# A change to a kernel

A Trainium2 kernel in Tile. Each change is traced through the code before it is run; then its result is given, and at the end why.

## The inputs

From the reference program:

~~~python
D_MODEL = 1024
BATCH = 1
SEQ = 1024
DEPTH = 1
ATT_GROUPS = ((128, 1), (512, 4), (2048, 16))
ATT_HEADS_PER_GROUP = 8
ATT_HEAD_DIM = 64
N_ATT_HEADS = len(ATT_GROUPS) * ATT_HEADS_PER_GROUP
ATT_QKV = N_ATT_HEADS * ATT_HEAD_DIM
ATT_WIDTH = ATT_HEADS_PER_GROUP * ATT_HEAD_DIM
ALIBI_MAX_EXP = 8.0
NEG_INF = -1e30
HGRN_EXPAND = 128
HGRN_HEADS = D_MODEL // HGRN_EXPAND
HGRN_KEY = HGRN_EXPAND
HGRN_VAL = D_MODEL // HGRN_HEADS
HGRN_FDIM = HGRN_HEADS * HGRN_KEY
HGRN_WIDTH = HGRN_HEADS * HGRN_VAL
HGRN_CHUNK = 64
D_FF = ((8 * D_MODEL + 3 * 256 - 1) // (3 * 256)) * 256
DEEPNORM_ALPHA = (2.0 * DEPTH) ** 0.25
DEEPNORM_BETA = (8.0 * DEPTH) ** -0.25
LN_EPS = 1e-5
RMS_EPS = 1e-6
IN_SPLITS = (ATT_QKV, ATT_QKV, ATT_QKV,
             HGRN_FDIM, HGRN_FDIM, HGRN_FDIM,
             HGRN_WIDTH, HGRN_WIDTH,
             D_MODEL, D_MODEL)
IN_COL_SCALE = (1.0, 1.0, DEEPNORM_BETA, 1.0, 1.0, 1.0, DEEPNORM_BETA, 1.0, 1.0, 1.0)
def setup_inputs(seed: int = 0) -> dict:
    key = jax.random.key(seed)
    ks = jax.random.split(key, 20)
    f32 = jnp.float32
    def nrm(k, shape, scale):
        return jax.random.normal(k, shape, f32) * scale
    x = nrm(ks[0], (BATCH, SEQ, D_MODEL), 1.0)
    ln_in_g = 1.0 + nrm(ks[1], (D_MODEL,), 0.02)
    ln_in_b = nrm(ks[2], (D_MODEL,), 0.02)
    piece_keys = jax.random.split(ks[3], len(IN_SPLITS))
    w_in = jnp.concatenate(
        [nrm(pk, (DEPTH, D_MODEL, c), (D_MODEL ** -0.5) * sc)
         for pk, c, sc in zip(piece_keys, IN_SPLITS, IN_COL_SCALE)], axis=-1)
    hgrn_lb = nrm(ks[4], (2, DEPTH + 1, HGRN_FDIM), 0.1)
    hgrn_norm_g = 1.0 + nrm(ks[5], (DEPTH, HGRN_VAL), 0.02)
    w_att_up = nrm(ks[6], (DEPTH, ATT_WIDTH, D_MODEL), ATT_WIDTH ** -0.5)
    w_hgrn_up = nrm(ks[7], (DEPTH, HGRN_WIDTH, D_MODEL), HGRN_WIDTH ** -0.5)
    w_o = nrm(ks[8], (DEPTH, D_MODEL, D_MODEL), (D_MODEL ** -0.5) * DEEPNORM_BETA)
    ln1_g = 1.0 + nrm(ks[9], (DEPTH, D_MODEL), 0.02)
    ln1_b = nrm(ks[10], (DEPTH, D_MODEL), 0.02)
    w_ffn_in = nrm(ks[11], (DEPTH, D_MODEL, 2 * D_FF), (D_MODEL ** -0.5) * DEEPNORM_BETA)
    w_ffn_out = nrm(ks[12], (DEPTH, D_FF, D_MODEL), (D_FF ** -0.5) * DEEPNORM_BETA)
    ln2_g = 1.0 + nrm(ks[13], (DEPTH, D_MODEL), 0.02)
    ln2_b = nrm(ks[14], (DEPTH, D_MODEL), 0.02)
    return {"x": x, "ln_in_g": ln_in_g, "ln_in_b": ln_in_b, "w_in": w_in,
            "hgrn_lb": hgrn_lb, "hgrn_norm_g": hgrn_norm_g,
            "w_att_up": w_att_up, "w_hgrn_up": w_hgrn_up, "w_o": w_o,
            "ln1_g": ln1_g, "ln1_b": ln1_b, "w_ffn_in": w_ffn_in, "w_ffn_out": w_ffn_out,
            "ln2_g": ln2_g, "ln2_b": ln2_b}
def setup_inputs(seed=0):
    import zlib
    import numpy as np
    out = dict(_drawn_inputs(seed))
    spreads = {}
    factors = {'hgrn_lb': 8.0,
     'hgrn_norm_g': 23.431,
     'ln1_g': 7.75,
     'ln1_b': 7.914,
     'ln2_g': 20.715,
     'ln2_b': 21.707,
     'w_att_up': 4.952}
    for name, (base, spread) in spreads.items():
        noise = np.random.default_rng([zlib.crc32(name.encode()), seed]).standard_normal(out[name].shape)
        drawn = base * np.exp(spread * noise) if base else spread * noise
        out[name] = __import__('jax').numpy.asarray(drawn.astype(out[name].dtype))
    for name, factor in factors.items():
        out[name] = (out[name] * factor).astype(out[name].dtype)
    return out
~~~

## The kernel

This version passes the check below. Parts that the changes do not touch are left out, as marked.

~~~python
import math
from contextlib import ExitStack
import numpy as np
import concourse.bass as bass
import concourse.tile as tile
from concourse import mybir
from concourse._compat import with_exitstack
F32 = mybir.dt.float32
F32R = mybir.dt.float32r
I32 = mybir.dt.int32
AF = mybir.ActivationFunctionType
OP = mybir.AluOpType
# ... lines 13 to 15 left out
D = 1024
T = 1024
KT = D // 128
HALF = 512
# ... lines 20 to 32 left out
def make_tables():
# ... lines 34 to 36 left out
    for tau in range(4):
# ... lines 38 to 40 left out
        parts.append(t)
    i, u = p // 32, p % 32
    m = np.zeros((128, 8, 4, 2), np.float32)
    for tt in range(8):
        tok = (128 * tt - 64 + p) % T
        m[p, tt, tok % 4, tok // 512] = 1.0
    parts.append(m.reshape(128, 64))
    c = np.arange(256)
    rel = 64 + p[:, None] - c[None]
    parts.append(np.where(np.abs(rel) <= 64, -np.abs(rel), NEG).astype(np.float32))
    c = np.arange(192)
    for h in range(2):
        s = 128 * h + 4 * u + i
        rel = s[:, None] - (c[None] + 64 * h)
        parts.append(np.where(np.abs(rel) <= 64, -4 * np.abs(rel), NEG).astype(np.float32))
    c = np.arange(128)
    for h in range(2):
        e, il = i // 2, i % 2
        rel = 32 * h + u[:, None] - (c % 64)[None]
        same = il[:, None] == (c // 64)[None]
        parts.append(np.where(same, -16 * np.abs(rel), NEG).astype(np.float32))
    half = p // 64
    parts.append(((p[:, None] <= p[None]) | (half[:, None] > half[None])).astype(np.float32))
    parts.append(((p % 64)[:, None] >= np.arange(64)[None]).astype(np.float32))
# ... lines 65 to 68 left out
class Block:
    evac_ahead = 1000
    def __init__(self, ctx, tc, x, ln_in_g, ln_in_b, w_in, hgrn_lb, hgrn_norm_g, w_att_up, w_hgrn_up,
# ... lines 72 to 76 left out
        self.wa, self.wr, self.wo = w_att_up[0], w_hgrn_up[0], w_o[0]
# ... lines 78 to 82 left out
        self.psum = ctx.enter_context(tc.tile_pool(name="psum", bufs=1, space=PSUM))
        self.cst = ctx.enter_context(tc.tile_pool(name="cst", bufs=1))
        self.tiny = ctx.enter_context(tc.tile_pool(name="tiny", bufs=1))
# ... lines 86 to 88 left out
        dram = ctx.enter_context(tc.tile_pool(name="dram", bufs=1, space=DRAM))
# ... lines 90 to 97 left out
        self.ahs_d = scratch("ahs", 8)
# ... lines 99 to 115 left out
    def consts(self):
# ... lines 117 to 119 left out
        def rest():
            nc.scalar.dma_start(tb[:, 128:192], self.tabs[:, 640:704])
            nc.scalar.dma_start(tb[:, 192:384], self.tabs[:, 1600:TABW])
        self.rest = rest
# ... lines 124 to 136 left out
    def columns(self, pool):
# ... lines 138 to 141 left out
        for k, names in enumerate(((("in", 0), ("in", 1)), (("1", 0), ("1", 1), self.lbw, self.ng))):
            rows, r = pool.tile([64, 128], F32, name=f"vrows{k}"), 0
            for z in names:
                src, n = (self.ln[z[0]][z[1]], 8) if isinstance(z, tuple) else (z, 32 if z is self.lbw else 1)
                nc.scalar.dma_start(rows[r:r + n, :], bass.AP(tensor=src.tensor, offset=src.offset,
                                                              ap=[[128, n], [1, 128]]))
                r += n
            parts.append((rows, r))
            yield
        for k, (rows, r) in enumerate(parts):
            ps = self.ps_sd()
            nc.tensor.transpose(ps[:, :r], rows[:r, :], self.ident[:r, :r])
# ... lines 154 to 158 left out
            yield
    def vec_bcast(self, pool, src, name):
        t = pool.tile([128, D], F32, name=name)
        self.nc.scalar.dma_start(t, bass.AP(tensor=src.tensor, offset=src.offset, ap=[[0, 128], [1, D]]))
        return t
    def stats(self, pool, y, tag):
        nc = self.nc
        st = self.tiny.tile([128, 2, 6], F32, name=f"bn{tag}", tag="bnst", bufs=3)
        for j in range(2):
            nc.vector.bn_stats(st[:, j, :], y[:, HALF * j:HALF * (j + 1)])
        mv = self.tiny.tile([128, 4], F32, name=f"mv{tag}", tag="bnmv", bufs=3)
        self.rstd(mv, st)
        return mv
    def rstd(self, mv, st):
        nc = self.nc
        nc.vector.bn_aggr(mv[:, 0:2], st)
        nc.vector.tensor_scalar(mv[:, 2:3], mv[:, 1:2], LN_EPS, None, op0=OP.add)
        nc.gpsimd.tensor_tensor(mv[:, 2:3], mv[:, 2:3], self.mhalf[:, 0:1], OP.pow)
    def split(self, hi, lo, src, eng_hi="act", eng_lo="pool", key=None):
        nc = self.nc
        ins = nc.scalar.copy(hi, src) if eng_hi == "act" else nc.vector.tensor_copy(hi, src)
        if key == "x":
            self.ordered("xhi", ins)
        elif key == "w":
            last = self.gates.pop(0)
            if last:
                self.behind(ins, last)
            key = None
        self.cast = ins.ins.name
        e = nc.gpsimd if eng_lo == "pool" else nc.vector
        ins = e.tensor_sub(lo, src, hi.bitcast(F32))
        if key:
            self.ordered(key, ins)
        return ins
# ... lines 193 to 212 left out
    def weights(self, w, r0, nk, c0, pool=None, bufs=2):
        nc, wp = self.nc, pool or self.wp
        raw = self.wraw.tile([128, nk, 128], F32, name="w_raw", tag="wraw", bufs=bufs)
        nc.sync.dma_start(raw, w[r0:r0 + 128 * nk, c0:c0 + 128].rearrange("(k p) c -> p k c", p=128))
        out = []
        for k0 in range(0, nk, 4):
            hi, lo = self.granules(pool)
            self.split(hi, lo, raw[:, k0:k0 + 4, :])
            out += [(hi[:, k, :], lo[:, k, :]) for k in range(4)]
        return out
    def mm3(self, ps, whi, wlo, xhi, xlo, first, last, **kw):
# ... lines 224 to 226 left out
        self.product = nc.tensor.matmul(ps, wlo, xhi, start=False, stop=last, **kw).ins.name
    def project(self, w, nk, c0, xhi, xlo, evac):
        self.project_many([(w, nk, c0, evac, self.weights(w, 0, nk, c0))], xhi, xlo)
    def project_many(self, jobs, xhi, xlo):
        for h in range(2):
            s = slice(HALF * h, HALF * (h + 1))
            for _, nk, _, evac, ws in jobs:
                ps = self.ps_pj()
                for k, (hi, lo) in enumerate(ws):
                    self.mm3(ps, hi, lo, xhi[:, k, s], xlo[:, k, s], k == 0, k == nk - 1)
                with self.tc.high_priority(offset=self.evac_ahead):
                    evac(h, ps)
# ... lines 239 to 249 left out
        self.xb[n] = [self.xp.tile([128, 4, HALF], F32R, name=f"x{n}{z}", tag=f"x{n}{z}", bufs=1) for z in ("hi", "lo")]
    def phase0(self, pool, work):
# ... lines 252 to 256 left out
        w21 = [self.half("v21") for _ in range(4)]
# ... lines 258 to 263 left out
        def load(n=1):
            for _ in range(n):
                tt = len(xs)
                xs.append(pool.tile([128, D], F32, name="xt", tag="xt", bufs=7))
                for h in range(2 if tt == 0 else 1):
                    s = slice(HALF * h, HALF * (h + 1)) if tt == 0 else slice(0, D)
                    self.queued(xs[tt][:, s], self.x[128 * tt:128 * (tt + 1), s])
        def stats(tt):
            st = self.tiny.tile([128, 2, 6], F32, name="bn0", tag="bnst", bufs=3)
            for j in range(2):
                dve(nc.vector.bn_stats(st[:, j, :], xs[tt][:, HALF * j:HALF * (j + 1)]))
            mv = self.mv0[:, tt, :]
            dve(nc.vector.bn_aggr(mv[:, 0:2], st))
# ... lines 277 to 282 left out
        def turn(tt, q, ks=range(4)):
# ... lines 284 to 299 left out
        def hi(name, k, src, b=None):
            z = self.xb[name][0][:, k, :]
            return act(z, src[k], AF.Copy if b is None else AF.Identity, **({} if b is None else {"bias": b}))
        def lo(name, k, src, b=None):
# ... lines 304 to 307 left out
        def run(n=1):
            for _ in range(n):
                next(work)
        cols = self.columns(pool)
        load(4)
        next(cols)
        run()
        load(2)
        run()
        load()
        run()
        stats(0)
        next(cols)
        next(cols)
        for tt in range(4):
# ... lines 323 to 344 left out
        load()
        for tt in range(4):
# ... lines 347 to 352 left out
        self.rest()
        strict = False
        for tt in range(4, 8):
# ... lines 356 to 381 left out
        diff = self.tiny.tile([128, 4], F32, name="diff", tag="bnmv", bufs=3)
        nc.gpsimd.tensor_sub(diff, self.col["bin"][:, 4:8], self.col["bin"][:, 0:4])
        run(2)
        self.forms("t3")
        for k in range(4):
            hi("t3", k, w11, diff[:, k:k + 1])
            last = lo("t3", k, w11, diff[:, k:k + 1])
        run(2)
        self.forms("b22")
        for k in range(4):
            hi("b22", k, w22, bias[1][k])
            lo("b22", k, w22, bias[1][k])
        run()
        for k in range(4):
            self.behind(nc.gpsimd.tensor_sub(w21[k], w21[k], z2[k]), last.ins.name)
        self.forms("t4")
        for k in range(4):
            hi("t4", k, w21)
            lo("t4", k, w21)
        for _ in cols:
            pass
    def residual(self, pool, vecs):
# ... lines 404 to 418 stand in the diff
            return ps
        if g == 1 and kind != "q":
            return ps.rearrange("p (s r) -> p r s", r=4)
        return ps.rearrange("p (u i r) -> p r i u", i=4, r=4)
    @staticmethod
    def order_dst(t, g, kind):
        if g == 0:
            return t
        if g == 1 and kind != "q":
            return t.rearrange("p (r s) -> p r s", r=4)
        return t.rearrange("p (r i u) -> p r i u", r=4, i=4)
    def plain(self, dst, g=0, kind="v"):
        nc = self.nc
        def evac(l, ps, add):
            t = self.evh()
            o, s = self.order_dst(t, g, kind), self.order_src(ps, g, kind)
            if add is None:
                nc.scalar.copy(o, s)
            else:
                self.left(nc.vector.tensor_tensor(o, self.order_src(add, g, kind), s, OP.add))
            nc.sync.dma_start(dst[:, HALF * l:HALF * (l + 1)], t)
        return evac
    def tanhs(self, dst):
        nc = self.nc
        def evac(l, ps, add):
# ... lines 444 to 448 left out
        return evac
    def silu2(self, dst):
        nc = self.nc
        def evac(l, ps, add):
# ... lines 453 to 459 left out
        return evac
    def tiles(self):
        out, units = [], []
        for i in range(4):
            for h in (2 * i, 2 * i + 1):
                d = self.hg_d[h]
                for n, col, f in (("t0", HF, self.tanhs), ("t1", HB, self.tanhs), ("q", HQ, self.silu2),
                                  ("v", HI, self.plain), ("g", HG, self.silu2)):
                    out.append((col + 128 * h, f(d[n])))
                units.append((len(out), h, self.hgrn_pre, self.hgrn_side))
            for g in (1, 2, 0):
                for kind, off in (("q", AQ), ("k", AK), ("v", AV)):
                    out.append((off + 512 * g + 128 * i, self.plain(self.at_d[i][kind, g], g, kind)))
                if g == 2:
                    units.append((len(out), i, self.att_pre, self.att_far))
            units.append((len(out), i, self.near_pre, self.att_near))
        for i in range(16):
            out.append((GA + 128 * i, self.tanhs(self.tg_d[i])))
        return out, units
    ORDER = (1, 2, 6, 5, 7, 3, 4)
    def leave(self, pair, p, ps, s, keep, k1, k5):
        (_, f), (_, h) = pair
        with self.tc.high_priority(offset=self.evac_ahead):
            if p in (1, 6):
                s["u"] = keep(ps, k1)
            elif p == 5:
                s["m5"] = keep(ps, k5)
# ... lines 487 to 502 left out
    def stream(self, tiles, pool):
        nc, tc = self.nc, self.tc
        self.cols = [c for c, _ in tiles]
# ... lines 506 to 509 left out
        after = {6: "a11", 7: "a21", 3: "a12", 4: "a22"}
        A, first = [{}, {}], {}
        for g in range(2):
            A[g]["a11"] = self.block(0, g, "a11")
        yield
        for g in range(2):
            first[g, 1] = self.block(1, g, "a11", pool)
        for g in range(2):
            A[g]["a12"] = self.block(0, g, "a12")
        yield
        for b in ("a21", "a22"):
            for g in range(2):
                A[g][b] = self.block(0, g, b)
        yield
        state = [[{}, {}], [{}, {}]]
        ready = {}
        def early(n):
            return tc.high_priority(offset=self.evac_ahead if n > 1 else 0)
        def sums(i):
# ... lines 529 to 531 left out
            a = A[g]
            with early(n):
                if p == 6:
                    a["s1"] = self.blk.tile([128, 4, 128], F32, name="ws1", tag=f"s1{g}", bufs=1)
                    self.behind(nc.vector.tensor_add(a["s1"], a["a21"], a["a22"]))
                    nc.vector.tensor_sub(a["a11"], a["s1"], a["a11"])
                    nc.gpsimd.tensor_sub(a["a21"], a["a22"], a["a11"])
                    a["s3"], a["s2"] = a["a21"], a["a11"]
                elif p == 3:
                    self.behind(nc.vector.tensor_sub(a["a12"], a["a12"], a["s2"]))
                    a["s4"] = a["a12"]
        def prep(i):
# ... lines 544 to 546 left out
            if n == 1 and p == 2:
                first[g, 2] = self.block(1, g, "a12", pool)
            with early(n):
                ready[i] = self.granules()
                self.split(*ready[i], first[g, p] if n == 1 and p < 3 else A[g][self.PRODUCTS[p][0]],
                           key="w" if i < 4 else None)
            if p in after and 4 * n + 4 < len(tiles):
                A[g][after[p]] = self.block(n + 1, g, after[p])
# ... lines 555 to 558 left out
        def keep(ps, tag):
            t = self.ws.tile([128, HALF], F32, name="wkeep", tag=tag, bufs=1)
            nc.scalar.copy(t, ps)
            return t
        for i in range(3):
            prep(i)
        yield
        for i, (n, g, p) in enumerate(seq):
# ... lines 567 to 581 left out
            self.leave(tiles[4 * n + 2 * g:4 * n + 2 * g + 2], p, ps, s, keep,
                       f"k{5 if (n, p) == (1, 1) else 1}{g}", f"k5{g}")
            yield 4 * n + 2 * g + 2 if p == 4 else 0
    def slot(self, n, name, shape=(T,), dt=F32):
# ... lines 586 to 618 left out
    def att_bias(self, j, g):
        c0, c1 = ((0, 256), (256, 640), (640, 896))[g]
        n, two = c1 - c0, [self.half("bias") for _ in range(2 if g == 1 else 1)]
# ... lines 622 to 632 left out
    FAR = [(s, 128, s, 0) for s in (2, 3, 4, 5, 8)] + [(2, 640, 5, 640), (3, 640, 8, 640), (4, 640, 9, 0)]
# ... lines 634 to 636 left out
    def att_far(self, j, qk):
# ... lines 638 to 644 left out
        tiles = {n: self.slot(n, "pf") for n in (2, 3, 4, 5, 8)}
        tiles[9] = self.smt.tile([128, 256], F32, name="pf", tag="pf", bufs=1)
# ... lines 647 to 650 left out
        def P2(r, hd):
            s1, _, s, o = self.FAR[2 * r + hd]
# ... lines 653 to 655 left out
        yield 2
        for r in range(4):
            pss = [self.ps_sd() for _ in range(2)]
# ... lines 659 to 666 left out
            if r % 2:
                yield 2
        v1, v2 = self.fetch(0, "v1", d["v", 1], True), self.fetch(1, "v2", d["v", 2])
        k2 = k2.rearrange("p (h r i m) -> p r i h m", h=2, r=4, i=4)
        for b in range(2):
            pss = [self.ps_sd().rearrange("p (t c) -> p t c", t=4) for _ in range(2)]
# ... lines 673 to 686 left out
        for r in range(4):
            for hd in range(2):
                s1, _, s2, _ = self.FAR[2 * r + hd]
                for h in range(2):
                    c = 2 * r + h
                    if s1 == s2:
# ... lines 693 to 703 left out
        yield 2
        V1 = self.turned(v1.rearrange("p (k d) -> p k d", k=8), lambda kt: v1[:, 128 * kt:128 * kt + 128])
        self.turned(V2, lambda kt: V2[:, kt, :])
        yield 2
# ... lines 708 to 723 left out
        yield 1
        turn1(2)
        turn2(0)
        yield 1
# ... lines 728 to 731 left out
        yield 2
# ... lines 733 to 756 left out
        yield -1
    def to_rows0(self, perm, src):
# ... lines 759 to 765 left out
        for n, name in enumerate(("N12r", "L12r")):
# ... lines 767 to 770 left out
            out.append(self.att_small(name))
# ... lines 772 to 776 left out
    def att_near(self, j, pre):
# ... lines 778 to 782 left out
        yield 1
        P = []
        def rows(tt, hd):
# ... lines 786 to 789 left out
        for b in range(4):
            pss = [self.ps_sd().rearrange("p (t c) -> p t c", t=2) for _ in range(2)]
            P.append(self.slot((3, 4, 5, 8)[b], "p0", (2, 2, 256)))
# ... lines 793 to 815 left out
            for hd in range(2):
                for tt in (2 * b, 2 * b + 1):
                    for p, z in rows(tt, hd):
                        nc.scalar.activation(z, z, AF.Exp, bias=N0[p, hd, tt:tt + 1], scale=QSCALE,
                                             accum_out=L0[p, hd, tt:tt + 1])
            if b % 2:
                yield 2
# ... lines 823 to 836 left out
        yield 2
        kw = dict(skip_group_check=True)
        def tile(tt, hd):
            return P[tt // 2][:, hd, tt % 2, :]
        for b in range(4):
# ... lines 842 to 848 left out
            if b % 2:
                yield b
# ... lines 851 to 862 left out
        for kt in range(8):
            c = 128 * (kt % 4)
            todo.append((kt, O[kt // 4], c + (64 if kt == 0 else 0), c + 128, kt, 192 if kt == 0 else 128))
            t = kt + 1
            todo.append((kt, O[t % 8 // 4], 128 * (t % 4), 128 * (t % 4) + (64 if t == 8 else 128), t % 8, 0))
# ... lines 868 to 882 left out
        yield -1
# ... lines 884 to 914 left out
    def hgrn_dir(self, h, d, st):
        nc = self.nc
        ga, gb, gna = (z[:, d, h:h + 1] for z in (self.ga, self.gb, self.gna))
        t3 = st[f"t{d}"].rearrange("p (c i) -> p c i", i=128)
        q3 = st["q"].rearrange("p (c i) -> p c i", i=128)
        A = st["fa"][:, HALF * d:HALF * d + HALF].rearrange("p (c i) -> p c i", i=64)
        B = self.slot(7 + d, "fb", (8, 66))
        if d == 0:
            nc.gpsimd.memset(A[:, :, 0:1], 0.0)
            nc.gpsimd.memset(B[:, :, 65:66], 0.0)
            nc.scalar.activation(A[:, :, 1:64], t3[:, :, 65:128], AF.Identity, bias=gb, scale=ga)
            nc.scalar.activation(B[:, :, 0:65], t3[:, :, 0:65], AF.Identity, bias=gb, scale=ga)
        else:
            nc.gpsimd.memset(A[:, :, 63:64], 0.0)
            nc.gpsimd.memset(B[:, :, 0:1], 0.0)
            nc.scalar.activation(A[:, :, 0:63], t3[:, :, 0:63], AF.Identity, bias=gb, scale=ga)
# ... lines 931 to 936 left out
        scan(A, 64, d == 1)
# ... lines 938 to 943 left out
        yield
        for c in (slice(0, 4), slice(4, 8)):
            nc.vector.reciprocal(qd[:, c, far], A[:, c])
# ... lines 947 to 949 left out
        nc.vector.scalar_tensor_tensor(qd[:, :, far], q3[:, :, far], CQ, A, op0=OP.mult, op1=OP.mult)
        nc.vector.scalar_tensor_tensor(qd[:, :, near], q3[:, :, near], CQ, qd[:, :, near], op0=OP.mult, op1=OP.mult)
        st["qd", d], st["ki", d] = qd, t3
        dec = st["dec", d] = self.smt.tile([128, 3, 8], F32, name="dec", tag="dec", bufs=4)
        nc.gpsimd.tensor_copy(dec[:, 0, :], A[:, :, 63 if d == 0 else 0])
        nc.gpsimd.tensor_copy(dec[:, 1, :], B[:, :, 0 if d == 0 else 65])
        nc.gpsimd.tensor_mul(dec[:, 2, :], dec[:, 0, :], dec[:, 1, :])
    def hgrn_keys(self, st, d):
        nc, out = self.nc, []
        for b in (0, 1) if d == 0 else (1, 0):
            pt, kT = self.ps_sd(), self.half3("hkT")
            for k in range(4):
                nc.tensor.transpose(pt[:, 128 * k:128 * (k + 1)], st["ki", d][:, 4 * b + k, :], self.ident)
            nc.scalar.copy(kT, pt.rearrange("p (k c) -> p k c", k=4))
            out.append(kT)
        return out
    def hgrn_states(self, st, d, kT, vT):
        nc, dec = self.nc, st["dec", d]
# ... lines 968 to 970 left out
        for b in range(2):
            ps = self.ps_sd().rearrange("p (k c) -> p k c", k=4)
            part = [(jj, c, cs[4 * b + jj + 1]) for jj, c in enumerate(cs[4 * b:4 * b + 4]) if c != cs[-1]]
            for jj, c, _ in part:
# ... lines 975 to 989 left out
    def hgrn_scores(self, st, b):
        nc = self.nc
        px = self.ps_sd().rearrange("p (k c) -> p k c", k=4)
        py = self.ps_sd()[:, :256].rearrange("p (k c) -> p k c", k=4)
        N_, F_ = slice(0, 64), slice(64, 128)
        for jj in range(4):
            c = 4 * b + jj
            kf, qf, kb, qb = (st[n, d][:, c, :] for d in range(2) for n in ("ki", "qd"))
# ... lines 998 to 1010 left out
    def hgrn_out(self, st, b, am, vT, S):
        nc = self.nc
        po = self.ps_sd().rearrange("p (k c) -> p k c", k=4)
        for jj in range(4):
            c = 4 * b + jj
            terms = [(am[:, jj, :], vT[:, c, :])]
            if c > 0:
                terms.append((st["qd", 0][:, c, :], S[0][:, c, :]))
            if c < 7:
                terms.append((st["qd", 1][:, c, :], S[1][:, c, :]))
# ... lines 1021 to 1023 left out
        sq, on = self.half3("hsq"), self.half3("hon")
# ... lines 1025 to 1030 left out
    def hgrn_side(self, h, st):
        nc = self.nc
        v = self.fetch(5, "hv", self.hg_d[h]["v"])
        st["fa"] = self.slot(6, "fa")
        for d in range(2):
            for _ in self.hgrn_dir(h, d, st):
                yield 1
            if d == 0:
                yield 1
        sg = self.fetch(8, "hg", self.hg_d[h]["g"])
        yield 1
        vT = self.turned(v.rearrange("p (k d) -> p k d", k=8), lambda c: v[:, 128 * c:128 * c + 128])
        k0 = self.hgrn_keys(st, 0)
        yield 3
        S = {0: self.hgrn_states(st, 0, k0, vT)}
        k1 = self.hgrn_keys(st, 1)
        yield 3
        S[1] = self.hgrn_states(st, 1, k1, vT)
        yield 3
        am = [self.hgrn_scores(st, b) for b in range(2)]
        yield -2
        on = [self.hgrn_out(st, b, am[b], vT, S) for b in range(2)]
        yield 2
# ... lines 1054 to 1060 left out
    def pool(self, name, side="left"):
        return self.tc.tile_pool(name=name, bufs=1, side=side, reuse_waits="tile")
    def load_split(self, pool, src, hi, lo):
        raw = pool.tile([128, T], F32, name="st_raw", tag="st", bufs=4)
        self.nc.sync.dma_start(raw, src)
        self.split(hi, lo, raw)
    def phase1(self):
        tiles, units = self.tiles()
        blkpool, wspool, xpool = (self.pool(n, "right") for n in ("blk", "ws1", "xT"))
        self.blk, self.ws, self.xp = (z.__enter__() for z in (blkpool, wspool, xpool))
# ... lines 1071 to 1074 left out
        self.sm = self.evp = side.enter_context(self.pool("sm"))
        self.smt = side.enter_context(self.pool("smt"))
        self.pad(self.smt, SMT_PAD)
        self.cst1 = side.enter_context(self.pool("cst1"))
# ... lines 1079 to 1082 left out
        self.slp = side.enter_context(self.pool("slp"))
        there, wait, pre, now, late, free = 0, 0, None, None, -4, True
        for k in work:
            there = k or there
            if now:
                wait -= 1
                if wait <= 0:
                    w = next(now, None)
                    if w is None:
                        now = None
                    free = free or w is None or w < 0
                    wait = abs(w or 0)
            if units and there >= units[0][0]:
                n, i, fetch, rest = units[0]
                if free and pre is None:
                    pre = fetch(i)
                if now is None:
                    now, wait, free = rest(i, pre), 1, False
                    pre, units = None, units[1:]
            elif not units and not now:
                if late < 0:
                    pass
                elif late == 0:
                    side.close()
                    self.attp, self.stp, resp = (self.pool(z) for z in ("attp", "stp", "resp"))
                    ap, self.sp, self.evp = (z.__enter__() for z in (self.attp, self.stp, resp))
                    self.ap = ap
                    self.ah, self.al = (ap.tile([128, 4, T], F32R, name=f"att_{z}", tag=z, bufs=1) for z in ("hi", "lo"))
                elif late % 6 == 4 and late <= 22:
                    i = late // 6
                    self.load_split(self.sp, self.att_d[i], self.ah[:, i, :], self.al[:, i, :])
                late += 1
# ... lines 1115 to 1127 stand in the diff
            self.wrpool = self.pool("wr", "right")
            self.wraw = self.wrpool.__enter__()
            self.wspool = self.pool("ws", "right")
            self.ws = self.wspool.__enter__()
            self.rawpool = self.pool("rawp", "right")
            self.rawp = self.rawpool.__enter__()
            self.recp = self.pool("recp")
            rp = self.recp.__enter__()
            self.rh, self.rl = (rp.tile([128, KT, T], F32R, name=n) for n in ("rec_hi", "rec_lo"))
            mpool = self.pool("mp", "right")
            mp = mpool.__enter__()
            m0 = [self.rawp.tile([128, 2, HALF], F32, name=f"mT0{k}", tag="fraw", bufs=4) for k in range(4)]
            m1 = mp.tile([128, KT, HALF], F32, name="mT1")
            def mrow(k, h):
                return m1[:, k, :] if h else m0[k // 2][:, k % 2, :]
            sp = self.sp
            def tgate(i):
                t = sp.tile([128, T], F32, name="tg", tag="st", bufs=4)
                nc.sync.dma_start(t, self.tg_d[i])
                return t
            for d in range(8):
                t = tgate(d)
                def evac(h, ps, d=d, t=t):
                    s = slice(HALF * h, HALF * (h + 1))
                    nc.vector.scalar_tensor_tensor(mrow(d, h), t[:, s], 1.0, ps, op0=OP.add, op1=OP.mult)
                self.load_split(sp, self.rec_d[d], self.rh[:, d, :], self.rl[:, d, :])
                self.project(self.wa, 4, 128 * d, self.ah, self.al, evac)
# ... lines 1155 to 1179 stand in the diff
            raws = []
            def follow():
                mpool.__exit__(None, None, None)
                self.ffn_pools()
                self.again = {n: self.ffn_again(n) for n in ("b22", "t3")}
            def rest(t, y):
                with self.tc.high_priority(offset=2 * self.evac_ahead if t == 7 else 0):
                    mv = self.stats(yp, y, "1")
                    if t == 7:
                        nc.vector.tensor_scalar(y[:, 0:HALF], y[:, 0:HALF], mv[:, 0:1], mv[:, 2:3], op0=OP.subtract,
                                                op1=OP.mult)
                        self.normalise(yp, y[:, HALF:D], y[:, HALF:D], mv)
                    else:
                        self.normalise(yp, y, y, mv)
                    self.h1_blocks(yp, t, y, w11, last=t >= 3, then=follow if t == 7 else None)
                nc.scalar.dma_start(self.n1_d[t], y)
            for t in range(8):
                ms = []
                for k0 in (0, 4):
                    mh, ml = self.granules()
                    tk = slice(128 * (t % 4), 128 * (t % 4) + 128)
                    if t < 4:
                        for k in (0, 2):
                            self.split(mh[:, k:k + 2, :], ml[:, k:k + 2, :], m0[(k0 + k) // 2][:, :, tk],
                                       eng_lo="dve" if t == 0 and k0 else "pool")
                    else:
                        self.split(mh, ml, m1[:, k0:k0 + 4, tk])
                    ms += [(mh[:, k, :], ml[:, k, :]) for k in range(4)]
                y = yp.tile([128, D], F32, name="y1", tag="y1", bufs=2)
                nc.sync.dma_start(y, self.ahs_d[t])
                def half(hh, y=y, ms=ms, t=t):
                    ps = self.ps_pj()
                    for k, (mh, ml) in enumerate(ms):
                        whi, wlo = (z[:, k, :] for z in wo[hh])
                        self.mm3(ps, mh, ml, whi, wlo, k == 0, k == KT - 1)
# ... lines 1215 to 1221 left out
                if t == 1:
                    second[0](1)
                    rest(0, second[1])
                half(1)
                if t in (5, 6):
                    raws.append(self.ffn_raws(t - 5))
                if t == 6:
                    raws.append(self.ffn_raws(2, self.wraw, "wraw", 2))
                if t == 7:
                    self.first_groups = [self.wino_project(raws[f], lambda *a, f=f: self.first_evac[f](*a), 1 + f)
                                         for f in range(3)]
                    for g in self.first_groups:
                        next(g)
                rest(t, y)
    PRODUCTS = {5: ("s1", "t1"), 1: ("a11", "b11"), 2: ("a12", "b21"), 6: ("s2", "t2"), 3: ("s4", "b22"),
                7: ("s3", "t3"), 4: ("a22", "t4")}
    def h1_blocks(self, pool, t, y, w11, last=False, then=None):
# ... lines 1239 to 1241 left out
        def put(name, v):
            hi, lo = self.xb[name]
            self.split(hi[:, :, c], lo[:, :, c], v,
                       eng_lo="dve" if last else "pool")
# ... lines 1246 to 1269 left out
            nc.vector.scalar_tensor_tensor(t1[:, k, :], ps[k], gc[:, k:k + 1], w11[k][:, c], op0=OP.mult,
                                           op1=OP.subtract)
        b22 = scaled(1, self.transposed(y, 1), (0, 1, 2, 3) if t < 7 else (0, 2))
        put("t1", t1)
        nc.vector.tensor_sub(t2, b22, t1)
        put("t2", t2)
        later(0, "b22", b22)
        t3 = tmp()
        for k in range(4):
            nc.vector.scalar_tensor_tensor(t3[:, k, :], t2[:, k, :], bc[:, k:k + 1], w11[k][:, c], op0=OP.subtract,
                                           op1=OP.subtract)
        later(1, "t3", t3)
        if then:
            then()
        t4 = tmp()
        hi, lo = (z[:, :, c].bitcast(F32) for z in self.xb["b21"])
        nc.vector.tensor_sub(t4, hi, t2)
        nc.vector.tensor_add(t4, t4, lo)
        later(2, "t4", t4)
    def wino_a(self, A, name):
        nc = self.nc
        how = {"s1": ("a21", "a22", OP.add, nc.vector), "s2": ("s1", "a11", OP.subtract, nc.vector),
               "s3": ("a11", "a21", OP.subtract, nc.gpsimd), "s4": ("a12", "s2", OP.subtract, nc.vector)}
        if name not in A:
            a, b, op, e = how[name]
            A[name] = o = A["sum"]()
            e.tensor_tensor(o, A[a], A[b], op)
        return A[name]
    def wino_project(self, raws, evac, ahead=0):
        nc = self.nc
        A = {"sum": lambda: self.ws.tile([128, 4, 128], F32, name="wsum", tag="wsum", bufs=3)}
        for i, r in enumerate(raws):
            for j in range(2):
                A[f"a{i + 1}{j + 1}"] = r[:, 4 * j:4 * j + 4, :]
        banks = {}
        def product(n, bank, first):
            a, b = self.PRODUCTS[n]
            hi, lo = self.granules()
            self.split(hi, lo, self.wino_a(A, a))
            xhi, xlo = self.xb[b]
            if first:
                banks[bank] = self.ps_pj() if ahead > 1 and bank != 2 or not ahead and bank == 2 else self.ps_sd()
            ps = banks[bank]
            for k in range(4):
                self.mm3(ps, hi[:, k, :], lo[:, k, :], xhi[:, k, :], xlo[:, k, :], first and k == 0, k == 3,
                         skip_group_check=True)
            return ps
        def keep(ps, pool=None, tag="wkeep", bufs=3):
            with self.tc.high_priority(offset=self.evac_ahead):
                t = (pool or self.ws).tile([128, D if pool else HALF], F32, name="wkeep", tag=tag, bufs=bufs)[:, :HALF]
                nc.scalar.copy(t, ps)
            return t
        def out(i, l, ps, add):
            with self.tc.high_priority(offset=self.evac_ahead):
                evac(i, l, ps, add)
        if not ahead:
            m5 = keep(product(5, 2, True))
            yield
        m1 = keep(product(1, 1, True))
        c11 = product(2, 3, True)
        if ahead:
            yield
# ... lines 1332 to 1338 stand in the diff
        out(0, 1, product(3, 2, False), u2)
        out(1, 1, product(7, 1, False), m5)
        yield
        out(1, 0, product(4, 1, False), None)
    def ffn_raws(self, f, pool=None, tag="fraw", bufs=4, after=None):
        out = []
        for c in (128 * f, D_FF + 128 * f):
            r = (pool or self.rawp).tile([128, KT, 128], F32, name="f_raw", tag=tag, bufs=bufs)
            ins = self.nc.sync.dma_start(r, self.wfi[:, c:c + 128].rearrange("(k p) c -> p k c", p=128))
            if after:
                self.behind(ins, after)
            out.append(r)
        return out
    def ffn_pools(self):
        self.abpool, self.fgpool = (self.pool(n, "right") for n in ("abp", "fg"))
        self.abp, self.fg = (z.__enter__() for z in (self.abpool, self.fgpool))
    def ffn_again(self, n):
        out = []
        for k in (0, 2):
            r = self.fg.tile([128, 2, HALF], F32, name="t_raw", tag="fgh" if k else "fgl", bufs=2)
            out.append((k, r, self.nc.sync.dma_start(r, self.td[("b22", "t3", "t4").index(n)][:, k:k + 2, :]).ins.name))
        return out
    def ffn_in(self):
        nc, fg = self.nc, self.fg
# ... lines 1363 to 1369 stand in the diff
            self.xb["t4"] = [hb.tile([128, 4, HALF], F32R, name=f"xt4{z}") for z in ("hi", "lo")]
            acts = [None] * NF
            def evac_of(f):
                c = acts[f] = fp.tile([128, T], F32, name="fc", tag="fc", bufs=4)
                th = fp.tile([128, T], F32, name="fth", tag="fth", bufs=2)
                def gate(s):
                    nc.scalar.activation(th[:, s], c[:, s], AF.Tanh, scale=0.5)
                    nc.vector.scalar_tensor_tensor(th[:, s], th[:, s], 1.0, c[:, s], op0=OP.add, op1=OP.mult)
                def evac(i, l, ps, add):
                    s = slice(HALF * l, HALF * (l + 1))
                    if i == 0:
                        nc.vector.tensor_add(c[:, s], add, ps)
                        if l or f > 2:
                            gate(s)
                        return
                    if not l and f < 3:
                        gate(s)
                    u = ps
                    if add is not None:
                        u = add
                        nc.vector.tensor_add(u, u, ps)
                    nc.vector.scalar_tensor_tensor(c[:, s], th[:, s], 0.5, u, op0=OP.mult, op1=OP.mult)
                    if l == 0 or f % 2:
                        nc.sync.dma_start(self.gd[4 if l else 1 + f % 2][:, f // 2], c[:, s])
                return evac
            def sums(f):
                a11, a21, a12, a22 = (acts[f - 1 + i][:, HALF * l:HALF * (l + 1)] for i in range(2) for l in range(2))
                t = fg.tile([128, T], F32, name="fs", tag="fgl", bufs=2)
                s4 = fg.tile([128, T], F32, name="fs4", tag="fgh", bufs=2)[:, 0:HALF]
                s1, s2 = (t[:, HALF * i:HALF * (i + 1)] for i in range(2))
                nc.vector.tensor_add(s1, a21, a22)
                nc.vector.tensor_sub(a21, a11, a21)
                nc.vector.tensor_sub(s2, s1, a11)
                nc.vector.tensor_sub(s4, a12, s2)
                for p, z in ((5, s1), (6, s2), (7, a21), (3, s4)):
                    nc.sync.dma_start(self.gd[p][:, f // 2], z)
            def vecs(v):
                t = self.abp.tile([128, D], F32, name="ab", tag="ab", bufs=2)
                nc.scalar.dma_start(t, bass.AP(tensor=v.tensor, offset=v.offset, ap=[[0, 128], [1, D]]))
                ab.append(t)
            self.first_evac = [evac_of(f) for f in range(3)]
            b22_load = self.again["b22"][1][2]
            for n in ("b22", "t3", "t4"):
                hi, lo = self.xb[n]
                for k, r, _ in self.again[n] if n in self.again else self.ffn_again(n):
# ... lines 1415 to 1427 stand in the diff
                if f % 2 == 0:
                    sums(f - 1)
                next(grp)
                held = grp
                if f == 3:
                    for v in self.ln["1"]:
                        vecs(v)
                if 5 <= f < 21 and f % 2:
                    t = f // 2 - 2
                    n = fp.tile([128, D], F32, name="res", tag="fc", bufs=4)
                    nc.sync.dma_start(n, self.n1_d[t])
                    nc.vector.scalar_tensor_tensor(n, n, ALPHA, ab[0], op0=OP.mult, op1=OP.mult)
                    nc.vector.scalar_tensor_tensor(n, ab[1], ALPHA, n, op0=OP.mult, op1=OP.add)
                    nc.scalar.dma_start(self.ahs_d[t], n)
            self.first_rows = []
            for f in range(6):
                p, tag, n = (self.rawp, "fraw", 4) if f < 4 else (self.abp, "ab", 2)
                r = p.tile([128, D], F32, name="w_rows", tag=tag, bufs=n)
                nc.sync.dma_start(r, self.wfo[256 * f:256 * f + 128, :])
                self.first_rows.append(r)
            next(held, None)
            sums(NF - 1)
        for z in (self.fpool, self.fgpool, self.h1p, self.attp):
            z.__exit__(None, None, None)
    def ffn_out(self):
        nc, NP = self.nc, NF // 2
        with ExitStack() as es:
            fob = es.enter_context(self.pool("fob"))
            def place(z, f, dt=F32):
                return fob.tile([128, HALF], dt, name=f"w{z}_{f}", tag=f"w{z}_{f}", bufs=1)
            EARLY = len(self.first_rows)
            W = {(z, f): place(z, f) for z in ("11", "21", "12", "22") for f in range(NP) if z[0] == "2" or f >= EARLY}
            for f, t in enumerate(self.first_rows):
                W["11", f], W["12", f] = t[:, 0:HALF], t[:, HALF:D]
            Y = [fob.tile([128, D], F32, name=f"y{t}") for t in range(8)]
            bn = [fob.tile([128, 2, 6], F32, name=f"st{t}") for t in range(8)]
            g2, b2 = (fob.tile([128, D], F32, name=n) for n in ("g2", "b2"))
            def load(z, f):
                i, k = int(z[0]) - 1, int(z[1]) - 1
                r = 128 * (2 * f + i)
                self.queued(W[z, f], self.wfo[r:r + 128, HALF * k:HALF * (k + 1)])
# ... lines 1469 to 1479 left out
            for n, z in enumerate(order):
                todo.setdefault(n + NP - EARLY if z[0] != "last" or z[1] < EARLY else 5 * NP + z[1], []).append(z)
            def acts(p, f):
                while len(raws) < 3 and pairs:
                    q, k, m = pairs.pop(0)
                    n = min(2, NP - k)
                    raws[q, k] = (self.wraw, self.wraw, self.abp)[m].tile(
# ... lines 1487 to 1492 left out
            def pair(src):
                n = src.shape[1]
                hi, lo = (self.ws.tile([128, HALF], F32R, name=f"g{tag}", tag=tag, bufs=3)[:, :n]
                          for tag in ("wsum", "wkeep"))
                self.split(hi, lo, src, eng_lo="dve", key="sums")
                return hi, lo
            def weights(src):
                hi, lo = (z.rearrange("p k c -> p (k c)") for z in self.granules())
                self.split(hi, lo, src, eng_lo="dve", key="sums")
                return hi, lo
            def extra(z, f):
                b = {k: W.get((k, f)) for k in ("11", "12", "21", "22")}
                if z == "last":
                    last[f] = place("11", f, F32R), place("12", f, F32R)
                    self.split(*last[f], b["21"], eng_lo="dve", key="sums")
# ... lines 1508 to 1513 left out
            def prep(i):
# ... lines 1515 to 1519 left out
                while loaded < min(len(loads), 4 + 3 * i // 2):
                    load(*loads[loaded])
                    loaded += 1
                src = t2s[f] if p == 6 else W[{1: "11", 2: "21", 5: "11", 7: "12", 3: "22"}[p], f]
                ready[i] = a, weights(src)
# ... lines 1525 to 1555 left out
            def end(t, now):
                finish(t)
                if t < 6:
                    stores.append((now + 3, t))
# ... lines 1560 to 1566 left out
            for i, (p, f) in enumerate(seq):
# ... lines 1568 to 1570 left out
                if p in (1, 6) and 4 <= f < 8:
                    t = f if p == 6 else f - 4
                    self.queued(Y[t], self.ahs_d[t])
                if p == 5 and f < 2:
                    t, v = (g2, b2)[f], self.ln["2"][f]
                    self.queued(t, bass.AP(tensor=v.tensor, offset=v.offset, ap=[[0, 128], [1, D]]))
# ... lines 1577 to 1588 left out
            def load4(c):
                if c < len(chunks):
                    (g, f), n = chunks[c], min(4, NP - chunks[c][1])
                    pool, bufs = ((self.wraw, 2), (self.wraw, 2), (self.abp, 1))[c % 3]
# ... lines 1593 to 1631 left out
def kernel(**inputs):
# ... lines 1633 to 1636 left out
    for name in _INS + ["tabs"]:
        a = make_tables() if name == "tabs" else np.ascontiguousarray(inputs[name])
        arrays[f"in_{name}_dram"] = a
        args.append(nc.dram_tensor(f"in_{name}_dram", a.shape, mybir.dt.from_np(a.dtype), kind="ExternalInput").ap())
    args.append(nc.dram_tensor("out_0_dram", (1, T, D), F32, kind="ExternalOutput").ap())
# ... lines 1642 to 1645 left out
~~~

## The check

Each version is built for the chip and then run in the instruction-level simulator with its race detector on. The run must end, and the outputs must be finite and agree with the reference within bounds. A version can fail by a data race, a semaphore race, a deadlock, NaN or inf, wrong values, a read of memory that it has not written, or a refusal by the build. The simulator fills memory that was never written with NaN and refuses most reads of bytes that still belong to an earlier tile. Tile gives a tile its slot at its first write; tiles of one tag take their slots in the order in which the code first writes them, while other ready work may be reordered; a deadlock over slots is found when the kernel is built.

## Change 1, to the kernel above

~~~diff
--- before.py
+++ after.py
@@ -404,15 +404,24 @@
         nc = self.nc
         g, b = self.ln["in"]
         gb, bb = self.vec_bcast(vecs, g, "ginb"), self.vec_bcast(vecs, b, "binb")
+        rows = []
+        def load(tt):
+            rows.append(pool.tile([128, D], F32, name="a0", tag="st", bufs=4))
+            nc.sync.dma_start(rows[tt], self.x[128 * tt:128 * (tt + 1), :])
+        load(0)
+        yield
         for tt in range(8):
-            a = pool.tile([128, D], F32, name="a0", tag="st", bufs=4)
-            nc.sync.dma_start(a, self.x[128 * tt:128 * (tt + 1), :])
+            if tt:
+                nc.scalar.dma_start(self.ahs_d[tt - 1], rows[tt - 1])
+            if tt < 7:
+                load(tt + 1)
+            a = rows[tt]
             mv = self.mv0[:, tt, :]
             nc.scalar.activation(a, a, AF.Identity, bias=mv[:, 3:4], scale=mv[:, 2:3])
             nc.vector.scalar_tensor_tensor(a, a, ALPHA, gb, op0=OP.mult, op1=OP.mult)
             nc.vector.scalar_tensor_tensor(a, bb, ALPHA, a, op0=OP.mult, op1=OP.add)
-            nc.scalar.dma_start(self.ahs_d[tt], a)
             yield
+        nc.scalar.dma_start(self.ahs_d[7], rows[7])
     @staticmethod
     def order_src(ps, g, kind):
         if g == 0:
@@ -1115,13 +1124,15 @@
         assert late > 23, late
         for z in (resp, xpool, wspool, blkpool):
             z.__exit__(None, None, None)
-    def wo_chunk(self, hl, c, by="pool"):
+    def wo_chunk(self, wo, c):
         nc, wp = self.nc, self.wp
-        hi, lo = hl
         raw = self.wraw.tile([128, KT, 128], F32, name="w_raw", tag="wraw", bufs=2)
         nc.sync.dma_start(raw, self.wo[:, 128 * c:128 * c + 128].rearrange("(k p) c -> p k c", p=128))
         s = slice(128 * (c % 4), 128 * (c % 4) + 128)
-        self.split(hi[:, :, s], lo[:, :, s], raw, eng_lo=by)
+        def split():
+            hi, lo = wo[c // 4]
+            self.split(hi[:, :, s], lo[:, :, s], raw, eng_lo="dve")
+        return split
     def phase2(self):
         nc = self.nc
         with ExitStack() as es:
@@ -1155,25 +1166,35 @@
             wo = [[mp.tile([128, KT, HALF], F32R, name=f"wo0{n}") for n in ("hi", "lo")]]
             rows = self.pool("rows")
             rs = self.residual(sp, rows.__enter__())
+            ahead = self.weights(self.wr, 0, KT, 0)
+            next(rs)
+            split = None
             for d in range(8):
                 t = tgate(8 + d)
+                ws = ahead
+                if d < 7:
+                    ahead = self.weights(self.wr, 0, KT, 128 * (d + 1))
                 next(rs)
+                if d == 1:
+                    wo.append([self.ap.tile([128, KT, HALF], F32R, name=f"wo1{n}", tag=n, bufs=1) for n in ("hi", "lo")])
+                if split:
+                    split()
+                c = d // 2 + 4 * (d % 2)
+                split = self.wo_chunk(wo, c)
                 def evac(h, ps, d=d, t=t):
                     s = slice(HALF * h, HALF * (h + 1))
                     nc.vector.scalar_tensor_tensor(t[:, s], t[:, s], 1.0, ps, op0=OP.add, op1=OP.mult)
                     nc.vector.tensor_add(mrow(d, h), mrow(d, h), t[:, s])
-                self.project(self.wr, KT, 128 * d, self.rh, self.rl, evac)
-                if d == 1:
-                    wo.append([self.ap.tile([128, KT, HALF], F32R, name=f"wo1{n}", tag=n, bufs=1) for n in ("hi", "lo")])
-                if d:
-                    self.wo_chunk(wo[1 - d % 2], d // 2 + (0 if d % 2 else 3), "dve")
+                self.project_many([(self.wr, KT, 128 * d, evac, ws)], self.rh, self.rl)
+            split()
+            for _ in rs:
+                pass
             for z in (rows, self.recp, self.stp):
                 z.__exit__(None, None, None)
             self.h1p = self.pool("h1p")
             hp = self.h1p.__enter__()
             self.xb = {n: [hp.tile([128, 4, HALF], F32R, name=f"x{n}{z}") for z in ("hi", "lo")]
                        for n in ("t1", "b11", "b21", "t2")}
-            self.wo_chunk(wo[1], 7, "dve")
             yp = es.enter_context(self.pool("yp"))
             w11 = [(yp if k < 3 else self.ws).tile([128, HALF], F32, name="w11", tag=f"w11{k}" if k < 3 else "wsum",
                                                    bufs=1 if k < 3 else 3) for k in range(4)]
@@ -1332,7 +1353,7 @@
         out(0, 0, c11, m1)
         if ahead:
             m5 = keep(product(5, 2, True))
-            u2 = keep(product(6, 1, False), *((self.abp, "ab", 2) if ahead < 3 else ()))
+            u2 = keep(product(6, 1, False), *((self.abp, "ab", 2) if ahead < 3 else (self.hb, "u2", 1)))
             yield
         else:
             u2 = keep(product(6, 1, False))
@@ -1363,7 +1384,7 @@
         self.fpool = self.pool("ffn", "right")
         fp = self.fpool.__enter__()
         with ExitStack() as es:
-            hb = es.enter_context(self.pool("h1b"))
+            hb = self.hb = es.enter_context(self.pool("h1b"))
             for n, tag in (("b22", "hi"), ("t3", "lo")):
                 t = self.ap.tile([128, 2, 4, HALF], F32R, name=f"x{n}", tag=tag, bufs=1)
                 self.xb[n] = [t[:, i] for i in range(2)]
@@ -1415,13 +1436,13 @@
                     self.split(hi[:, k:k + 2, :], lo[:, k:k + 2, :], r, eng_lo="dve")
             ab = []
             held, *rest, grp = self.first_groups
-            for g in (held, *rest) * 2 + (held,):
+            for g in self.first_groups + [held, *rest, held]:
                 next(g, None)
             held = rest[0]
             for f in range(2, NF):
                 if f > 2:
                     grp = self.wino_project(nxt, evac_of(f))
-                next(grp)
+                    next(grp)
                 if f + 1 < NF:
                     nxt = self.ffn_raws(f + 1, after=b22_load if f == 2 else None)
                 next(held, None)
~~~

### Trace

**1. The diff, in order.**
- `residual`: rows come from tag "st" (4 slots) through `load(tt)`. The store to `ahs_d[tt-1]` moves one turn later, with one extra yield and a last store after the loop.
- `wo_chunk`: loads `raw` (tag "wraw", 2 slots) and returns a closure that splits it into `wo[c // 4]`.
- Second loop of `phase2`: weights of turn d+1 are prepared before the products of turn d. All eight chunks are loaded in the loop, each split one turn late.
- `wino_project`: `u2` of group 3 moves from `ws`/"wkeep" to a new tag "u2" (1 slot) in `self.hb`.
- `ffn_in`: `self.hb` is set. The second step of the third early group moves before the third steps of the first two. moves aside, the loop's first `next(grp)` is now only for f > 2.

**2. Residual rows.** Call the rows a and the gate tiles t. First writes under "st" run a0, t0, a1, t1, a2, t2, a3. The fifth, a2, needs one release. `nc.scalar.dma_start(self.ahs_d[tt - 1], rows[tt - 1])` at tt = 1 is written before `load(2)` and ends a0. t2 needs t0, which ends with the `evac` of d = 0. a3 follows the store of rows[1]. At d = 7, tt = 7 stores rows[6], and `for _ in rs: pass` stores rows[7]. All eight `ahs_d` rows are written before the `y1` loads. This closes.

**3. "wraw" slots.** The order is W0, W1, C0, W2, C1, W3, C2. C0 takes W0's slot, since W0 is split inside `weights`. W2 takes W1's slot in the same way. C0 is split at d = 1 before C1 is loaded, which frees the slot for C1. W3 takes W2's slot. In a middle turn, d = 4, the order is W5, split of C3, load of C4, the same pattern. At d = 7 there is no new W, and `split()` after the loop ends C7. No waiter stands before its releaser.

**4. Chunk indices.** `c = d // 2 + 4 * (d % 2)` gives 0, 4, 1, 5, 2, 6, 3, 7, so every chunk is covered. Chunk 4 is split at d = 2, after `wo.append` at d = 1. The new `wo1` tiles take tags "hi" and "lo" from `ah` and `al`, whose last readers are the `self.wa` products of the first loop. Every column of both halves is written before `half` reads it. This closes.

**5. Granules.** Is there room for two sets of weights? Each KT = 8 set takes two pairs, so W0 and W1 together hold four. The body of `granules` is left out. In the printed t loop, `second[0](1)` at t = 1 reads the `ms` of t = 0 after the two pairs of t = 1 are written, and that also holds four pairs. Depth four is therefore supported by code that works, and W2 waits only for products already written. This closes.

**6. The new `u2` home.** `(self.hb, "u2", 1)` is evaluated at the second step of group 3. The first steps run in `phase2` and stop at the first yield, and `self.hb` is set before the stepping in `ffn_in`. The name exists in time. The tile adds 4 KiB per partition. The total of the left side cannot be formed from the printed lines.

**7. New stepping order.** Name the groups g0, g1, g2. The old order was g0, g1, g0, g1, g0, and then g2's second step at f = 2. The new order is g0, g1, g2, g0, g1, g0. So all three second steps come before any third step. At f = 2 the old `next(grp)` is skipped, and the later one performs g2's third step, so the step counts agree.

**8. "wkeep", 3 slots.** After the first steps m1 of g0, g1 and g2 are live. Each second step runs `out(0, 0, c11, m1)` first and then keeps m5 in the slot that was freed. With g2's `u2` in `hb` the three m5 tiles fit exactly. The "ab" tag holds `u2` of g0 and g1 in its two slots. This closes.

**9. PSUM.** Bank 1 of g0 and bank 2 of all three groups come from `ps_sd`, so four are live after the second steps. g0's bank 3 is released by its first `out`. The depth of `ps_sd` is left out, so the count of four cannot be checked here and nothing is concluded from it.

**10. "wsum", 3 slots.** `A["sum"]` gives a tile of `tag="wsum", bufs=3` for each of s1, s2, s4 and s3. The first step uses a11 and a12 only, with no sum tile. The second step runs `product(5, ...)`, which makes s1 = a21 + a22, and then `product(6, ...)`, which makes s2 = s1 − a11. The third step runs `product(3, ...)`, which makes s4 = a12 − s2 in a new "wsum" tile. So s2 stays live from the second step until that subtraction in the third. `w11[3]` shares the tag, but its last reader belongs to t = 7, so it is written earlier.

First writes in the new order: g0.s1, g0.s2, g1.s1, g1.s2, g2.s1, g2.s2, g0.s4.
- After g0's second step: g0.s1 is released by its split and by s2, and g0.s2 is live.
- After g1's second step: g0.s2 and g1.s2 are live, with one slot free.
- g2.s1 takes the third slot.
- g2.s2 reads g2.s1, so it needs another slot while g2.s1 still holds its own. The holders are g0.s2, g1.s2 and g2.s1.

**11. Can any holder leave?** g2.s1 is released only after g2.s2 is computed, and g2.s2 has no slot. g0.s2 is released only after g0.s4 = a12 − g0.s2, whose output is a "wsum" tile first written after g2.s2. Tiles of one tag are first written in code order, so g0.s4 cannot go ahead. g1.s2 waits for g1.s4, later still. High priority covers only the evacuations, and no reordering of ready work helps. The cycle is g2.s2 → g0.s2's slot → g0.s4 → behind g2.s2.

**12. Same count on the old order.** g0.s2 and g1.s2 are live, and g0.s4 takes the third slot and releases g0.s2. g0.s3 and g1.s4 then follow. g2.s1 and g2.s2 come only after both third steps, when neither older s2 is held. Three slots are enough there, so the constant agrees with the passing version.

**13. Weighing.** The row, chunk, granule and "wkeep" changes close. The `hb` space and the `ps_sd` depth stay open. The "wsum" cycle does not depend on the schedule: the early order needs four slots where three exist, and only `u2` was given a new home. The forecast is a slot deadlock found while the kernel is built.

Verdict before the run: it deadlocks (chance of passing: 4 in 100).

### Result

The version deadlocked.

~~~text
DeadlockException: Deadlock detected!
Tile f_raw_14088 (needed by I-14089, InstDMACopy from kernel.py::1368) is waiting for a slot of tag 'fraw' of pool 'rawp' (bufs=4); all of that tag's slots are held by f_raw_13425, f_raw_13427, f_raw_13538, f_raw_13540.
Tile wsum_13967 (needed by I-13968, InstTensorTensor from kernel.py::1317) is waiting for a slot of tag 'wsum' (without tag= or offset=, a tile's tag is its name) of pool 'ws' (bufs=3); all of that tag's slots are held by wsum_13883, wsum_13925, wsum_13946.
Tile ab_14311 (needed by I-14312, InstDMACopy from kernel.py::1429) is waiting for a slot of tag 'ab' (without tag= or offset=, a tile's tag is its name) of pool 'abp' (bufs=2); all of that tag's slots are held by wkeep_13899, wkeep_13941.
If the tiles on a line above must be live at the same time, raise bufs= for their tag or give some of them another tag.
  line 1663, in kernel: with tile.TileContext(nc, schedule_with_timeline_sim=True) as tc:
~~~

## Trying a fix

Steps 10 and 11 found this fault. The "wsum" line names the holders wsum_13883, wsum_13925 and wsum_13946, which are g0.s2, g1.s2 and g2.s1, while wsum_13967 is g2.s2. The repair must keep one sum tile per group until its third step.

~~~diff
--- before.py
+++ after.py
@@ -1314,5 +1314,5 @@
         if name not in A:
             a, b, op, e = how[name]
-            A[name] = o = A["sum"]()
+            A[name] = o = A[a] if name == "s2" else A[b] if name == "s4" else A["sum"]()
             e.tensor_tensor(o, A[a], A[b], op)
         return A[name]
~~~

s2 overwrites s1 after product 5 has split s1, and s4 overwrites s2 after product 6 has split it. Three groups then hold exactly three slots; g0.s4 needs none and g0.s3 takes g0's ended slot. The "fraw" and "ab" waiters follow g0's and g1's later steps. No PSUM waiter was listed, which favours room for four `ps_sd` banks. Overwriting adds waits but no space. Chance of passing: 82 in 100.

The patched version passed the check.

The run confirms that one sum tile per group lets all three second steps come first, with the "u2" tile kept; the patched version was not run on a chip. The patch cures the fault. It gives up an overlap in every group: s2 now waits for the split of s1, and s4 for that of s2. "The repair must keep one sum tile" is too strong: further slots or another tag could do, if the space allows, which the printed lines do not show.

## Why change 1 failed

The rule comes from the message and the code: a tile keeps its slot until its last use, so a tile that stays live across a yield counts against `bufs` in every group stepped so far. Before the change, g2's second step came after both third steps, when the s2 tiles of g0 and g1 had ended, and three "wsum" slots were enough.

On a chip. The build stops while the instructions are being ordered, so no program exists and nothing reaches a chip.

The trace in hindsight. Steps 10 and 11 decided it, and they hold. Step 12's comparison with the old order holds on recount.

One sentence of step 11, "High priority covers only the evacuations", is false of the kernel as a whole: `rest` in `phase2` also uses `self.tc.high_priority` at t == 7, and `early(n)` in `stream` does too. It is true of `wino_project`, where it covers only `keep` and `out`, so the finding stands.

Steps 6 and 9 left the `hb` space and the `ps_sd` depth open, because the deciding lines are left out. The patched version keeps the "u2" tile and the new stepping order, and it builds and passes, which settles both for the check. Step 5 rested on the depth of `granules`, also left out, and the same pass supports it.

Step 13's count of four slots holds for the code as it stood, where each sum took a tile of its own.

To carry over. When generators that share a tag are stepped in a new order, list every tile that stays live across each yield and count the first writes in the new order against `bufs`. Do this for every shared tag, including temporaries whose release needs another tile of the same tag.
